# A change to a kernel

A Trainium2 kernel in raw Bass. Each change is traced through the code before it is run; then its result is given, and at the end why.

## The inputs

From the reference program:

~~~python
D_MODEL = 1024
BATCH = 1
SEQ = 512
DEPTH = 2
N_A_LAYERS = DEPTH // 2
N_B_LAYERS = DEPTH - N_A_LAYERS
SSM_EXPAND = 2
D_INNER = SSM_EXPAND * D_MODEL
SSM_HEAD_DIM = 64
SSM_HEADS = D_INNER // SSM_HEAD_DIM
SSM_GROUPS = 4
SSM_STATE = 128
CONV_WIDTH = 4
CHUNK = 256
CONV_DIM = D_INNER + 2 * SSM_GROUPS * SSM_STATE
SSM_IN_DIM = D_INNER + CONV_DIM + SSM_HEADS
MLA_HEADS = 16
QK_NOPE = 64
QK_ROPE = 32
V_HEAD = 64
Q_LORA = 384
KV_LORA = 256
ROPE_BASE = 10000.0
Q_BLOCK = 128
MLA_IN_DIM = Q_LORA + MLA_HEADS * V_HEAD
EPS = 1e-6
DEPTH_2 = 1
GRID_W = 64
CTX_LEN = 256
HEAD_DIM = 128
N_Q_HEADS = 8
N_KV_HEADS = 2
Q_PER_KV = N_Q_HEADS // N_KV_HEADS
ROPE_THETA = 10000.0
GLA_HEADS = 4
GLA_DK = D_MODEL // (2 * GLA_HEADS)
GLA_DV = D_MODEL // GLA_HEADS
GLA_GATE_RANK = 16
GLA_GATE_NORM = 16.0
GLA_CHUNK = 64
D_FF = 4 * D_MODEL
N_CTX_GROUPS = 6
D_IN = int(sum(IN_SIZES))
IN_OFFSETS = tuple(int(o) for o in np.cumsum(IN_SIZES)[:-1])
_drawn_inputs = setup_inputs
def setup_inputs(seed=0):
    out = dict(first_inputs(seed))
    for name, value in second_inputs(seed + 1).items():
        if name != "x":
            out[name + "_2"] = value
    return out
def setup_inputs(seed=0):
    import zlib
    import numpy as np
    out = dict(_drawn_inputs(seed))
    spreads = {}
    factors = {'g_pre': 4.94,
     'ssm_conv_b': 5.26,
     'ssm_g_out': 7.669,
     'kv_g_in': 8.0,
     'kv_g_latent': 8.0,
     'mla_g_q': 8.0,
     'g_final': 5.455,
     'ctx_2': 3.895,
     'c_ctx_2': 3.172,
     'norm1_2': 8.0,
     'q_norm_2': 8.0,
     'k_norm_2': 8.0,
     'w_gk_fwd_2': 5.293,
     'b_gk_fwd_2': 27.152,
     'w_gk_bwd_2': 4.656,
     'b_gk_bwd_2': 24.318,
     'gla_norm_2': 26.761,
     'norm2_2': 17.282,
     'ssm_D': 3.173}
    for name, (base, spread) in spreads.items():
        noise = np.random.default_rng([zlib.crc32(name.encode()), seed]).standard_normal(out[name].shape)
        drawn = base * np.exp(spread * noise) if base else spread * noise
        out[name] = jnp.asarray(drawn.astype(out[name].dtype))
    for name, factor in factors.items():
        out[name] = (out[name] * factor).astype(out[name].dtype)
    return out
~~~

## The kernel

This version passes the check below. Parts that the changes do not touch are left out, as marked.

~~~python
import numpy as np
import concourse.bass as bass
from concourse import mybir
from concourse.alu_op_type import AluOpType as ALU
from contextlib import ExitStack, contextmanager
F32 = mybir.dt.float32
F32R = mybir.dt.float32r
BF16 = mybir.dt.bfloat16
I32 = mybir.dt.int32
U8 = mybir.dt.uint8
ACT = mybir.ActivationFunctionType
AX = mybir.AxisListType
P = 128
T = 512
TT = T // P
D = 1024
# ... lines 17 to 34 left out
QLC, KVC = QL // P, KVL // P
QUAD = 4
CTX = 256
# ... lines 38 to 47 left out
GLH, DK, DV = 4, 128, 256
# ... lines 49 to 74 left out
ADA_STEPS = 4
# ... lines 76 to 153 left out
NORM_AT = _norm_table()
@contextmanager
def trips(eng, n):
    if n == 1:
        yield 0
    else:
        with eng.Fori(0, n) as i:
            yield i
class Steps:
    def __init__(self, eng, sem):
        self.eng, self.sem, self.n, self.base = eng, sem, 0, 0
# ... lines 165 to 167 left out
    def wait(self):
        self.eng.wait_ge(self.sem, self.base + self.n)
# ... lines 170 to 175 left out
def _build(nc, ins, out):
    KB = 1024
    ctx = ExitStack()
    with ctx:
        base = -(-nc.sbuf_base // 32) * 32
        SLAB = 222 * KB
        ctx.enter_context(nc.sbuf_tensor("slab", [P, SLAB // 4], F32))
# ... lines 183 to 196 left out
        def sem(name):
            if name not in sems:
                sems[name] = ctx.enter_context(nc.semaphore(name))
            return sems[name]
# ... lines 201 to 248 left out
        def bank(n, parts=slice(0, P), cols=slice(0, T)):
            return ps[parts, n, cols]
        ARENA, ARENA_END = 155 * KB, 208 * KB
        rows_at = fixed.at
        after = Region(ARENA_END, SLAB)
# ... lines 254 to 276 left out
        def count_ahead(eng, who):
            for name in COUNTED_AHEAD[who]:
                eng.sem_inc(sem(name), AHEAD)
# ... lines 280 to 287 left out
        def here(eng):
            eng.sem_inc(sem("waits_ended"), 1)
# ... lines 290 to 500 left out
        def split_high(act, stage, i, n, size=None):
# ... lines 502 to 504 left out
            if stage in HEAD_STAGES:
                for source, hi, _ in by_head(stage, s):
                    ins_ = nc.scalar.activation(hi, source, ACT.Copy)
                ins_.then_inc(hi_ready, 1)
                return
            nc.scalar.activation(flat(wh, s, size), flat(raw, s, size), ACT.Copy).then_inc(hi_ready, 1)
# ... lines 511 to 531 left out
        def accumulate(dst, w_hi, w_lo, x_hi, x_lo, before=None, ks=None, low=None):
# ... lines 533 to 542 left out
        def project(dst, stage, n, x_hi, x_lo, k, m, cols=None, before=None, ks=None, low=None):
            s, cols = slot(stage, n), cols or slice(0, m)
            vh, vl = flat(wh, s, k * m, k), flat(wl, s, k * m, k)
            return accumulate(dst, [vh[:, j, cols] for j in range(k)], [vl[:, j, cols] for j in range(k)],
                              [x_hi(j) for j in range(k)], [x_lo(j) for j in range(k)], before, ks,
                              None if low is None else lambda j: low(j, m))
        def done(eng, k, count=None, of=None):
            if of is not None:
                eng.wait_ge(of, count)
            eng.sem_inc(stage_done, 1)
            eng.wait_ge(stage_done, 3 * k)
# ... lines 554 to 615 left out
        def norm_high(act, name, dst, shift=None, n=T, at_=0, count=None):
            written = NORM_AT[name][2] + at_
            for j in range(count or NORM_AT[name][4]):
                act.wait_ge(norm_v_ready, written + j + 1)
                if shift is None:
                    ins = nc.scalar.activation(dst(j), normed_at_(name, written + j, n), ACT.Copy)
# ... lines 622 to 648 left out
        def norm_chunk(eng, name, at_=0):
            return lambda k: eng.wait_ge(norm_lo, NORM_AT[name][2] + at_ + k + 1)
        def norm_written(eng, name):
            eng.wait_ge(norm_lo, NORM_AT[name][2] + NORM_AT[name][4])
# ... lines 653 to 665 left out
        def load_rows(eng, sources):
            for name, col in sources:
                v = as_rows(ins[name])
                eng.dma_start(vrows[col % P:col % P + v.shape[0], col // P, :], v).then_inc(rows_in, 16)
# ... lines 670 to 676 left out
        def pe_start(pe):
# ... lines 678 to 692 left out
            for t, rows in enumerate((127, 128, 10)):
                ins_ = nc.tensor.transpose(bank(7)[:, t * P:t * P + rows], vrows[0:rows, t, :], ident[0:rows, 0:rows])
# ... lines 695 to 851 left out
        def act_start(act):
# ... lines 853 to 855 left out
            for c in range(DC):
                act.wait_ge(sem("x_turned"), c + 1)
                nc.scalar.activation(resid[:, c], bank(3 + c % 2), ACT.Copy).then_inc(sem("x_copied"), 1)
# ... lines 859 to 865 left out
        def act_mamba(act):
# ... lines 867 to 874 left out
            def take_conv(stage, i, g, n):
# ... lines 876 to 880 left out
                nc.scalar.activation(conv_in[:, n, PAD:PAD + T], bank(n % 2), ACT.Copy).then_inc(acc_free[n % 2], 1)
                split_ahead(act, stage, i, n)
            def take_ctx(c):
                act.wait_ge(sem("ctx_turned"), c // 2 + 1)
                nc.scalar.activation(ctx_f[:, c:c + 2].rearrange("p c t -> p (c t)"), bank(CTX_BANKS[c // 2]), ACT.Copy).then_inc(sem("ctx_copied"), 1)
# ... lines 886 to 962 left out
            def high(g, p):
                act.wait_ge(sem("gv_ready"), g * 4 + p + 1)
                nc.scalar.activation(bh[:, normed_at(g) + p], bank(2 + p % 2), ACT.Copy).then_inc(sem("ghi_ready"), 1)
# ... lines 966 to 977 left out
            for g in range(GROUPS - 1):
# ... lines 979 to 988 left out
                nc.scalar.activation(zs[:, 0], bank(0), ACT.Copy).then_inc(acc_free[0], 1)
# ... lines 990 to 1075 left out
        def dve_mamba(dve):
# ... lines 1077 to 1153 left out
            def modulate(m):
# ... lines 1155 to 1160 left out
                for k in range(2):
                    if k:
                        st.wait()
                    for a in range(2):
# ... lines 1165 to 1167 left out
                        else:
                            last = pair == ADA_STEPS - 1 and k == 1
                            ins_ = nc.vector.scalar_tensor_tensor(mod_part[:, block % 2, a] if last else o, w, scale, o, ALU.mult, ALU.add)
# ... lines 1171 to 1204 left out
            def heads(g):
                def take(pair):
                    take_y(pair)
                    take_gate(pair)
# ... lines 1209 to 1216 left out
                for h in range(GH):
# ... lines 1218 to 1225 left out
                    if h % 2 and h >= 3:
                        take((h - 3) // 2)
# ... lines 1228 to 1233 left out
                take(3)
# ... lines 1235 to 1337 left out
        def pe_mla(pe):
# ... lines 1339 to 1377 left out
            def project_q(u, piece, ks=range(QLC)):
                s, m = slot("mla_q", u), QLC * QUAD * NOPE
                part, cols = (slice(m, m + QLC * P), slice(0, P)) if piece == 0 else (slice(0, m), slice((piece - 1) * P, piece * P))
# ... lines 1381 to 1386 left out
                ins_ = accumulate(bank(b), [vh[:, k, cols] for k in range(QLC)], [vl[:, k, cols] for k in range(QLC)],
# ... lines 1388 to 1497 left out
        def act_mla(act):
# ... lines 1499 to 1530 left out
            def take_k(u):
                for pr in range(2):
                    act.wait_ge(sem("k_projected"), 2 * u + pr + 1)
                    nc.scalar.activation(keys[0][0:NOPE, 2 * u + pr], bank(pr, slice(0, NOPE)), ACT.Copy).then_inc(sem("k_taken"), 1)
                    nc.scalar.activation(keys[1][0:NOPE, 2 * u + pr], bank(pr, slice(NOPE, P)), ACT.Copy).then_inc(sem("k_taken"), 1)
                    act.wait_ge(sem("k_taken"), 4 * u + 2 * pr + 2)
                    act.sem_inc(acc_free[pr], 1)
            def take_q(u, piece):
                act.wait_ge(*((sem("q_projected"), 2 * u + piece + 1) if piece < 2 else (unit_done, unit("mla_q", 0, u) + 1 + CREDIT)))
                if piece == 0:
                    if u:
                        act.wait_ge(sem("q_roped"), QUAD * u)
                    nc.scalar.activation(q_rot[:], bank(0), ACT.Copy, scale=MLA_SCALE).then_inc(acc_free[0], 1)
# ... lines 1544 to 1547 left out
                nc.scalar.activation(query(h, slice(0, NOPE)), bank(b, slice(0, NOPE)), ACT.Copy, scale=MLA_SCALE).then_inc(sem("q_taken"), 1)
                nc.scalar.activation(query(h + 1, slice(0, NOPE)), bank(b, slice(NOPE, P)), ACT.Copy, scale=MLA_SCALE).then_inc(sem("q_taken"), 1)
# ... lines 1550 to 1560 left out
            def copy_turned(h, part):
# ... lines 1562 to 1565 left out
                for t in TURNS[part]:
                    ins_ = nc.scalar.activation(probs_t[h % 2][:, 0:t + 1, t * P:(t + 1) * P],
                                                bank(6 + part % 2)[:, n * P:n * P + SEEN[t]].rearrange("p (k n) -> p k n", n=P), ACT.Copy)
                    n += t + 1
                ins_.then_inc(sem("probs_copied"), 1)
            def gate_high(pair):
                act.wait_ge(sem("o_taken"), pair + 1)
                nc.scalar.activation(ah[:, pair], norm_v[:, 0], ACT.Copy).then_inc(sem("o_high"), 1)
# ... lines 1574 to 1615 left out
        def dve_mla(dve):
# ... lines 1617 to 1627 left out
            def sum_ctx():
                first, acc = NORM_AT["ctx"][1], norm_v[:, 2, 0:CTX]
                for j in range(first, first + DC):
                    dve.wait_ge(norm_sq_ready, j + 1)
                    if j > first:
                        dve.wait_ge(norm_sq_used, j)
                        nc.vector.tensor_tensor(acc, acc, norm_sq[:, j % 2, 0:CTX], ALU.add).then_inc(norm_sq_used, 1)
                    else:
                        nc.vector.tensor_copy(acc, norm_sq[:, j % 2, 0:CTX]).then_inc(norm_sq_used, 1)
# ... lines 1637 to 1841 left out
        before, before_c, total, total_e = [], [], [], []
# ... lines 1843 to 1849 left out
        MID = ("P1", "P5", "P6", "P3", "P7", "P2", "P4")
        MID_BANKS = ((2, 3), (4, 5), (2, 3), (4, 5), (2, 3), (6, 7), (2, 3))
        MID_BEGINS = (0, 1, 5)
        MID_FORMER = (-1, -4, 0, 1, 2, -2, 4)
        MID_QUARTER = ((0, 0), (1, 1), (0, 1), (0, 1), (1, 1), (0, 0), (1, 0))
        MID_SOURCE = (0, 0, 0, 3, 1, 2, 0)
        MID_UNITS = 2 * len(MID)
# ... lines 1857 to 1859 left out
        acc = at("acc", [P, TT, D], F32, 0)
# ... lines 1861 to 1869 left out
        COUNTS_ON = {"mid_high": ("exp_done", MH * TT), "mid_low": ("probs_ready", MH * TT),
                     "mid_done": ("probs_turned", 3 * MH), "quarters_summed": ("o_taken", MH // 2), "sums_ready": ("q_taken", MH),
                     "sums_high": ("probs_copied", 3 * MH), "sums_low": ("k_taken", MH)}
        def again(name, i=0, per=0, n=0):
            former, base_ = COUNTS_ON[name]
            return sem(former), i * per + (base_ + n)
        def counts(name):
            return sem(COUNTS_ON[name][0])
        def mid_unit(r, u):
            return 2 * r + u + 1
# ... lines 1880 to 1886 left out
        def mid_left(r, k, t):
            tok, late = slice(t * P, (t + 1) * P), slice(HALF + t * P, HALF + (t + 1) * P)
            return {"P1": (bh[:, k, tok], bl[:, k, tok]), "P2": (bh[:, DC // 2 + k, tok], bl[:, DC // 2 + k, tok]),
                    "P3": (sum_hi[:, S4, k, tok], sum_lo[:, S4, k, tok]), "P4": (bh[:, DC // 2 + k, late], bl[:, DC // 2 + k, late]),
                    "P5": (sum_hi[:, S1, k, tok], sum_lo[:, S1, k, tok]), "P6": (sum_hi[:, S2, k, tok], sum_lo[:, S2, k, tok]),
                    "P7": (bh[:, k, late], bl[:, k, late])}[MID[r]]
# ... lines 1893 to 1900 left out
        def pe_gqa(pe):
# ... lines 1902 to 1953 left out
            def scores(n):
# ... lines 1955 to 1966 left out
                for cols, dst in ((slice(0, T), bank(b)), (slice(T, TA), bank(b + 1)[:, 0:CTX])):
                    for k, (q, keys_) in enumerate(terms):
                        ins_ = nc.tensor.matmul(dst, q[:, j % 2, tile], keys_[:, j // QPK, cols], start=k == 0, stop=k == 2)
# ... lines 1970 to 2026 left out
        def act_gqa(act):
# ... lines 2028 to 2057 left out
            def high_k(n):
                act.wait_ge(sem("qk_ready"), k_at(n))
                nc.scalar.activation(k_hi[:, n], k_feat[:, n], ACT.Copy).then_inc(sem("qk_high"), 1)
            def high_q(j):
# ... lines 2062 to 2064 left out
                nc.scalar.activation(q_hi[:, j % 2], p_cos[:], ACT.Copy).then_inc(sem("qk_high"), 1)
# ... lines 2066 to 2072 left out
            def copy_turned(n):
# ... lines 2074 to 2076 left out
                nc.scalar.activation(g_probs_t[:, n % 2].rearrange("p k n -> p (k n)"), ps[:, 6:8].rearrange("p b n -> p (b n)")[:, 0:TA],
                                     ACT.Copy).then_inc(sem("g_copied"), 1)
            def high(j):
                act.wait_ge(sem("g_o"), TT * (j + 1))
                nc.scalar.activation(bh[:, j], bank(1), ACT.Copy).then_inc(sem("g_high"), 1)
            def stack_high(j):
                if j == 0:
                    nc.scalar.activation(wg_hi[:], wgk[:], ACT.Copy).then_inc(sem("decay_high"), 1)
                elif j == 1:
                    nc.scalar.activation(lr_s[QUARTER[1]], lr_s[QUARTER[0]].bitcast(F32), ACT.Copy).then_inc(sem("decay_high"), 1)
                elif j == 2:
                    for b in range(2):
                        act.wait_ge(acc_free[b], ACC0["lr"][b] + 2)
                    nc.scalar.activation(lr_s[QUARTER[3]], lr_s[QUARTER[2]].bitcast(F32), ACT.Copy).then_inc(sem("decay_high"), 1)
                elif j == 3:
                    nc.scalar.activation(wgs[QUARTER[2]], wg_hi[:].bitcast(F32), ACT.Copy).then_inc(sem("decay_high"), 1)
                elif j == 6:
                    act.wait_ge(sem("decay_low"), 2)
                    nc.scalar.activation(wgs[QUARTER[0]], wg_hi[:].bitcast(F32), ACT.Copy).then_inc(sem("decay_high"), 1)
            act.wait_ge(sem("lr_ctx"), 1)
            nc.scalar.activation(lr_s[QUARTER[0], T:TA], bank(1, slice(0, 32), slice(0, CTX)), ACT.Copy).then_inc(sem("decay_high"), 1)
            act.wait_ge(unit_done, unit("lr", 0, 0) + 1 + CREDIT)
            nc.scalar.activation(lr_s[QUARTER[0], 0:T], bank(0, slice(0, 32)), ACT.Copy).then_inc(sem("decay_high"), 1)
# ... lines 2100 to 2139 left out
        def dve_gqa(dve):
# ... lines 2141 to 2198 left out
            def lr_low(k, b, cols, src):
                dve.wait_ge(sem("decay_high"), k + 1)
                nc.vector.tensor_tensor(lr_s[QUARTER[2], cols], src, lr_s[QUARTER[0], cols].bitcast(F32), ALU.subtract).then_inc(acc_free[b], 1)
# ... lines 2202 to 2291 left out
        def act_branch(act, name):
            taken = sem(name + "_taken")
            late = 0
            def merged_high(c):
                nc.scalar.activation(merged_hi[:, c], merged[:, c], ACT.Copy).then_inc(sem("merged_high"), 1)
# ... lines 2297 to 2374 left out
        ORDER = (range(TT), range(TT - 1, -1, -1))
        DECAY_COLS = (slice(0, T), slice(T, TA))
        decay_bank = lambda h, c, part: bank(part if h else 4 + 2 * c + part)[:, 0:(T, CTX)[part]]
        def gla_free(eng, job, b):
            eng.wait_ge(acc_free[b], ACC0["gla"][b] + GLA_USE[job, b] + 1)
        def gla_taken(eng, job, b):
            eng.wait_ge(acc_free[b], ACC0["gla"][b] + GLA_USE[job, b] + 2)
        gla_sq = lambda h: pairs[0] if h == GLH - 1 else gated
        def gla_squares_sum(pe, h):
            last = h == GLH - 1
            pe.wait_ge(sem("gla_squared"), 2 * h + (1 if last else 2))
            pe.wait_ge(sem("level_taken"), (h + 1) * HEAD_LEVELS)
            for c in range(2 if last else 1):
                ins_ = nc.tensor.matmul(bank(5), ones[:], gla_sq(h)[:, c], start=c == 0, stop=c == 1 or not last)
            ins_.then_inc(sem("gla_sums"), 1)
        def pe_gla(pe):
            lows = {}
            def piece(job, part):
                kind, h, c = job
                if kind == "d":
                    if h:
                        gla_free(pe, job, part)
                    cols = DECAY_COLS[part]
                    nc.tensor.matmul(decay_bank(h, c, part), wgs[:, c, h * DK:(h + 1) * DK], lr_s[:, cols], start=True, stop=True).then_inc(sem("decay_in"), 1)
# ... lines 2399 to 2496 left out
        def act_gla(act):
            st = act_steps[0]
            mains = [job for job in GLA_UNITS if job[0] in "kv"]
            def evacuate(job, part):
# ... lines 2501 to 2512 left out
                if kind in "kv":
                    dst, off = (qk[s], T) if kind == "k" else (v_feat[c], 0)
                    if part == 1:
                        act.wait_ge(sem("gla_main"), mains.index(job) + 1)
                        nc.scalar.activation(dst[:, off:off + T], bank(0), ACT.Copy).then_inc(acc_free[0], 1)
                    elif part == 2:
                        act.wait_ge(unit_done, unit("gla", 0, n) + 1 + CREDIT)
                        nc.scalar.activation(dst[:, off + T:off + TA], bank(1)[:, 0:CTX], ACT.Copy).then_inc(acc_free[1], 1)
                        split_ahead(act, "gla", 0, n)
                elif part == 1:
                    act.wait_ge(unit_done, unit("gla", 0, n) + 1 + CREDIT)
                    if kind == "q":
                        nc.scalar.activation(qk[s][:, 0:T], bank(0), ACT.Copy, scale=DK ** -0.5).then_inc(acc_free[0], 1)
                    else:
                        if 0 < h < GLH - 1:
                            act.wait_ge(sem("gla_y"), 2 * h)
                        nc.scalar.activation(gos[h // 3][:, c], bank(c), ACT.Copy).then_inc(acc_free[c], 1)
# ... lines 2530 to 2568 left out
            def copy_k_hat(h, d):
# ... lines 2570 to 2572 left out
                nc.scalar.activation(k_hat_t[d][:, 0:TT].rearrange("p k n -> p (k n)"), bank(7), ACT.Copy)
                nc.scalar.activation(k_hat_t[d][:, TT:KT].rearrange("p k n -> p (k n)"), bank(6)[:, 0:CTX], ACT.Copy).then_inc(sem("k_hat_copied"), 1)
# ... lines 2575 to 2597 left out
            def high(h, cs):
                act.wait_ge(sem("gla_y"), 2 * h + cs[-1] + 1)
                ins_ = nc.scalar.activation(bh[:, 2 * h + cs[0]:2 * h + cs[-1] + 1].rearrange("p c n -> p (c n)"),
                                            gated[:, cs[0]:cs[-1] + 1].rearrange("p c n -> p (c n)"), ACT.Copy)
# ... lines 2602 to 2644 left out
        def dve_gla(dve):
# ... lines 2646 to 2688 left out
            def take(h, l):
                dve.wait_ge(sem("level_in"), h * HEAD_LEVELS + l + 2)
                dve.wait_ge(sem("level_taken"), h * HEAD_LEVELS + l + 1)
                nc.vector.copy_predicated(mix[:], level_mask[:, l].unsqueeze(1).broadcast_to([P, TT, P]),
                                          bank(5 - l % 2).rearrange("p (t n) -> p t n", n=P)).then_inc(sem("level_taken"), 1)
            def state(h, d, n):
# ... lines 2695 to 2700 left out
                else:
                    dve.wait_ge(sem("gla_state"), k - 1)
                    last = ORDER[d][n - 1]
                    nc.vector.scalar_tensor_tensor(s_state[:, d, n % 2], s_state[:, d, (n - 1) % 2], total_e[h % 2][:, d, last:last + 1],
                                                   bank(6 + d)[:, 0:DV], ALU.mult, ALU.add).then_inc(sem("gla_state"), 1)
            def copy_v(h, k):
                dve.wait_ge(sem("v_turned2"), h * 3 + k + 1)
                nc.vector.tensor_copy(vt[:, 2 * k:2 * k + 2].rearrange("p k d -> p (k d)"), bank(6 + k % 2)).then_inc(sem("vt_copied"), 1)
            def hat(h, d):
                dve.wait_ge(sem("factors"), h * 2 + d + 1)
                nc.vector.tensor_tensor(hats[d][:], hats[d][:], qk[h % 2][:], ALU.mult).then_inc(sem("k_hat_ready"), 1)
            def sum_squares(h):
                dve.wait_ge(sem("gla_squared"), 2 * h + 1)
                nc.vector.tensor_tensor(gla_sq(h)[:, 0], gla_sq(h)[:, 0], gla_sq(h)[:, 1], ALU.add).then_inc(sem("gla_squared"), 1)
            def scaled(h):
                dve.wait_ge(sem("gla_rstd"), h + 1)
                if h == GLH - 1:
                    dve.wait_ge(sem("gla_low"), 2 * h)
                for c in range(2):
                    ins_ = nc.vector.scalar_tensor_tensor(gated[:, c], bank(2 + c), V(V_GLAN + c), rstd[:], ALU.mult, ALU.mult)
                ins_.then_inc(sem("gla_scaled"), 1)
            def gate_outputs(h, cs):
                dve.wait_ge(sem("gla_scaled"), h + 1)
                dve.wait_ge(sem("gla_silu"), h + 1)
                part = slice(cs[0], cs[-1] + 1)
                nc.vector.tensor_tensor(gated[:, part], gated[:, part], gos[h // 3][:, part], ALU.mult).then_inc(sem("gla_y"), len(cs))
            def low(h, cs):
                dve.wait_ge(sem("gla_y"), 2 * h + cs[-1] + 1)
                dve.wait_ge(sem("gla_high"), 2 * h + cs[-1] + 1)
                part = slice(2 * h + cs[0], 2 * h + cs[-1] + 1)
                nc.vector.tensor_tensor(bl[:, part], gated[:, cs[0]:cs[-1] + 1], bh[:, part].bitcast(F32), ALU.subtract).then_inc(sem("gla_low"), len(cs))
            def head(h):
                more = h + 1 < GLH
                if h:
                    dve.wait_ge(sem("gla_o"), h)
                copy_v(h, 0)
                copy_v(h, 1)
                if h:
                    sum_squares(h - 1)
                gla_taken(dve, ("q", h, 0), 0)
                products(h, 0)
                distances(h, 1)
                copy_v(h, 2)
                dve.wait_ge(sem("level_in"), h * HEAD_LEVELS + 1)
                nc.vector.scalar_tensor_tensor(mix[:], bank(4).rearrange("p (t n) -> p t n", n=P), 2.0,
                                               ident[:].unsqueeze(1).broadcast_to([P, TT, P]), ALU.mult, ALU.mult).then_inc(sem("level_taken"), 1)
                hat(h, 0)
                for l in range(NL):
                    if l + 1 < NL:
                        products(h, l + 1)
                    if l == 0:
                        hat(h, 1)
                    if l + 2 < NL:
                        distances(h, l + 2)
                    elif l == NL - 2 and more:
                        distances(h + 1, 0)
                    if 2 <= l < 2 + TT:
                        for d in range(2):
                            state(h, d, l - 2)
                    take(h, l)
                    if l == 0 and h:
                        scaled(h - 1)
                    if more:
                        for d, part in {2: ((0, 0),), 3: ((0, 1),), 4: ((1, 0), (1, 1))}.get(l, ()):
                            gate_sums(h + 1, d, part)
                if h:
                    gate_outputs(h - 1, (0, 1))
                    low(h - 1, (0, 1))
            for d in range(2):
                for part in range(2):
                    gate_sums(0, d, part)
            st.wait()
            distances(0, 0)
            for h in range(GLH):
                head(h)
            scaled(GLH - 1)
            for c in range(2):
                gate_outputs(GLH - 1, (c,))
            for c in range(2):
                low(GLH - 1, (c,))
# ... lines 2781 to 2786 stand in the diff
            with trips(pe, UNITS["out"][2]) as i:
                for n in range(2):
                    low = unit_high(pe, "out", i, n)
                    pe.wait_ge(acc_free[n], i + (ACC0["out"][n] + 1))
                    project(bank(n), "out", n, chunk(merged_hi), chunk(merged_lo), DC, P, before=merged_chunk if n == 0 else None, low=low).then_inc(unit_done, 1)
            def turn_resid(k):
                t, half, b = OUT_TURNS[k]
                for c in range(DC // 2):
                    ins_ = nc.tensor.transpose(bank(b)[:, c * P:(c + 1) * P], resid[:, half * (DC // 2) + c, t * P:(t + 1) * P], ident[:])
                ins_.then_inc(sem("out_turned"), 1)
            for c in range(DC):
                ins_ = nc.tensor.matmul(bank(2 + c // 4)[:, c % 4 * P:(c % 4 + 1) * P], ones[:], gate_diag[:, c], start=True, stop=True)
            ins_.then_inc(sem("out_turned"), 1)
            for k in range(3):
                turn_resid(k)
            norm_pe_summed(pe, "norm2", norm_v[:, 1])
            pe.wait_ge(sem("out_copied"), 1)
            turn_resid(3)
            for b in range(2):
                pe.wait_ge(acc_free[b], ACC0["out"][b] + 1 + 4)
            turn_resid(4)
            stay_busy(1, 10)
            per_bank = 4
            def product(i, r):
                first, goes_on = isinstance(i, int) and i == 0, r not in MID_BEGINS
                for u in range(2):
                    vh, vl = mid_slot(r, u)
                    pe.wait_ge(*again("mid_high", i, MID_UNITS, mid_unit(r, u)))
                    if MID[r] in ("P1", "P2") and u == 0:
                        pe.wait_ge(sem("hid_low"), i * DC + DC - (MID[r] == "P1") + AHEAD)
                    elif MID[r] == "P5":
                        pe.wait_ge(*again("sums_low", i, DC // 2, MID_KS * (u + 1)))
                    for t in range(2):
                        dst = bank(MID_BANKS[r][t])
                        if u == 0 and (MID_FORMER[r] >= 0 or not first):
                            pe.wait_ge(sem("o_free"), i * MID_UNITS + 2 * MID_FORMER[r] + t + 1)
                        for n in range(MID_KS):
                            k = MID_KS * u + n
                            x_hi, x_lo = mid_left(r, k, t)
                            nc.tensor.matmul(dst, x_hi, vh[:, n], start=k == 0 and r in MID_BEGINS, stop=False, skip_group_check=goes_on)
                            nc.tensor.matmul(dst, x_lo, vh[:, n], start=False, stop=False, skip_group_check=goes_on)
                            if t == n == 0:
                                pe.wait_ge(*again("mid_low", i, len(mid_lows), mid_lows.index((r, u)) + 1))
                            ins_ = nc.tensor.matmul(dst, x_hi, vl[:, n], start=False, stop=k == DC // 2 - 1, skip_group_check=goes_on)
                        if u == 1 and t == 0:
                            ins_.then_inc(sem("out_turned"), 1)
                    ins_.then_inc(counts("mid_done"), 1)
            def block(i):
                first = isinstance(i, int) and i == 0
                if first:
                    lows = [unit_high(pe, "mlp", 0, n) for n in range(2)]
                    for n in range(2):
                        pe.wait_ge(acc_free[n], ACC0["mlp"][n] + 1)
                    ready = norm_chunk(pe, "norm2")
                    for k in range(DC + 1):
                        if k < DC:
                            done_0 = project(bank(0), "mlp", 0, chunk(ah), chunk(al), DC, P, before=ready, ks=[k], low=lows[0])
                            if k == DC - 1:
                                done_0.then_inc(unit_done, 1)
                        if k:
                            done_1 = project(bank(1), "mlp", 1, chunk(ah), chunk(al), DC, P, ks=[k - 1], low=lows[1])
                    done_1.then_inc(unit_done, 1)
                for n in range(2 if first else 0, DC):
                    if first and 4 <= n < 7:
                        if n > 4:
                            pe.wait_ge(sem("out_copied"), n - 3)
                        turn_resid(n + 1)
                    low = unit_high(pe, "mlp", i, n)
                    pe.wait_ge(acc_free[n % 2], i * per_bank + (ACC0["mlp"][n % 2] + 1 + n // 2))
                    project(bank(n % 2), "mlp", n, chunk(ah), chunk(al), DC, P, low=low).then_inc(unit_done, 1)
                if first:
                    pe.wait_ge(sem("out_copied"), 9)
                for r in range(len(MID)):
                    product(i, r)
            mlp_blocks(pe, block)
        def mlp_blocks(eng, block):
            block(0)
            with eng.Fori(1, UNITS["mlp"][2] - 1) as i:
                block(i)
            block(UNITS["mlp"][2] - 1)
        def act_end(act):
            with trips(act, UNITS["out"][2]) as i:
                for n in range(2):
                    split_ahead(act, "out", i, n)
                    act.wait_ge(acc_free[n], i + (ACC0["out"][n] + 2))
                    square_chunk(act, "norm2", col(resid, i * 2 + n), n)
            nc.scalar.preload_act_table_set(LN_EXP)
            norm_act(act, "norm2", None, D)
            norm_high(act, "norm2", chunk(ah), lambda j: mod[:, 3 * DC + j, 0:1])
            def load_quarter(i, q):
                if not (isinstance(i, int) and i == 0):
                    act.wait_ge(*again("mid_low", i, len(mid_lows)))
                    act.wait_ge(*again("quarters_summed", i, 8))
                here(act)
                k0, cols = DC // 2 * (q // 2), slice(T * (q % 2), T * (q % 2 + 1))
                src = mlp2[:, bass.ds(i, 1), k0:k0 + DC // 2, cols].rearrange("p a k n -> p (a k) n")
                act.dma_start(quarters[:, q], src).then_inc(quarter_in[q], 16)
            def mid_high(i, r, u):
                if MID[r] in ("P1", "P3", "P2"):
                    act.wait_ge(quarter_in[MID_SOURCE[r]], i * 16 + (QUARTER_FIRST + 16))
                else:
                    act.wait_ge(*again("quarters_summed", i, 8, {"P5": 1, "P7": 3, "P6": 5, "P4": 7}[MID[r]] + u))
                if r >= 2:
                    act.wait_ge(*again("mid_done", i, MID_UNITS, mid_unit(r - 2, u)))
                elif r == 1:
                    act.wait_ge(unit_done, i * DC + (unit("mlp", 0, DC - 2 + u) + 1 + CREDIT))
# ... lines 2893 to 2898 stand in the diff
                nc.scalar.activation(bh[:, m, HALF:T], sums[:, S3], ACT.Copy).then_inc(counts("sums_high"), 1)
            def hidden_square(i, n):
                act.wait_ge(acc_free[n % 2], i * 4 + (ACC0["mlp"][n % 2] + 1 + n // 2 + 1))
                act.wait_ge(sem("hid_low"), i * DC + max(n - 2, 0) + AHEAD)
                act.wait_ge(*again("sums_ready", i, 2 * DC, 4 * ((n - 3) // 2) + 4 if n >= 3 else 0))
                nc.scalar.activation(norm_v[:, n % 3], norm_sq[:, n % 2], ACT.Square).then_inc(sem("hid_ready"), 1)
            def block(i):
                for q in (0, 1, 3):
                    load_quarter(i, q)
                for n in range(DC):
                    act.wait_ge(unit_done, i * DC + (unit("mlp", 0, n) + 1 + CREDIT))
                    act.wait_ge(sem("hid_ready"), i * DC + max(n - 1, 0) + AHEAD)
                    nc.scalar.activation(norm_sq[:, n % 2], bank(n % 2), ACT.Relu).then_inc(acc_free[n % 2], 1)
                    if n < DC - 2:
                        split_ahead(act, "mlp", i, n)
                    hidden_square(i, n)
                    c, tok = hidden(n), slice(0, T if n % 2 else HALF)
                    act.wait_ge(sem("hid_ready"), i * DC + n + 1 + AHEAD)
                    nc.scalar.activation(bh[:, c, tok], norm_v[:, n % 3, tok], ACT.Copy).then_inc(sem("hid_high"), 1)
                    if n == 1:
                        for u in range(2):
                            mid_high(i, 0, u)
                    elif n == 2:
                        load_quarter(i, 2)
                    elif n >= DC - 2:
                        mid_high(i, 1, n - DC + 2)
                    if n % 2:
                        sums_high(i, n // 2)
# ... lines 2927 to 2932 stand in the diff
                        split_ahead(act, "mlp", i, n)
            mlp_blocks(act, block)
        def dve_end(dve):
            st = dve_steps[0]
            nc.vector.tensor_tensor(gate_diag[:], ident[:].unsqueeze(1).broadcast_to([P, DC, P]), mod[:, 5 * DC:6 * DC, 0:1].broadcast_to([P, DC, P]), ALU.mult)
            sums_clear(dve, "norm2")
            with trips(dve, UNITS["out"][2]) as i:
                st.enter(i, 1)
                dve.wait_ge(acc_free[1], i + (ACC0["out"][1] + 1))
                st(nc.vector.tensor_copy(gate_pair[:], mod[:, bass.ds(i * 2 + 2 * DC, 2), 0]))
                st.wait()
                for n in range(2):
                    dve.wait_ge(unit_done, i * 2 + (unit("out", 0, n) + 1 + CREDIT))
                    o = col(resid, i * 2 + n)
                    nc.vector.scalar_tensor_tensor(o, bank(n), gate_pair[:, n:n + 1], o, ALU.mult, ALU.add).then_inc(acc_free[n], 1)
                    sum_chunk(dve, "norm2", i * 2 + n, n)
            st.leave(UNITS["out"][2])
            sums_end(dve, "norm2")
            def copy_resid(k):
                t, half, b = OUT_TURNS[k]
                dve.wait_ge(sem("out_turned"), k + 2)
                nc.vector.tensor_copy(o_tok[:, t, half * T:(half + 1) * T], bank(b)).then_inc(sem("out_copied"), 1)
            dve.wait_ge(sem("out_turned"), 1)
            nc.vector.tensor_copy(gate_rows[:], ps[:, 2:4].rearrange("p b n -> p (b n)")).then_inc(sem("out_copied"), 1)
            for b in range(2):
                dve.wait_ge(acc_free[b], ACC0["out"][b] + 1 + 4)
            norm_dve(dve, "norm2", chunk(resid), lambda j: gain2[:, j:j + 1], chunk(ah), chunk(al), lambda j: mod[:, 3 * DC + j, 0:1])
            dve.wait_ge(norm_lo, NORM_AT["norm2"][2] + DC)
            copy_resid(0)
            copy_resid(1)
            COPIES = {0: (2, 3), 1: (4,), 4: (5,), 5: (6,), 6: (7,)}
            def mid_low(i, r, u):
                dve.wait_ge(*again("mid_high", i, MID_UNITS, mid_unit(r, u)))
                hi, lo = mid_slot(r, u)
                nc.vector.tensor_tensor(lo, mid_source(r, u), hi.bitcast(F32), ALU.subtract).then_inc(counts("mid_low"), 1)
            def quarter_sum(i, n, u, dst, src, read_by):
                if read_by is not None:
                    dve.wait_ge(*again("mid_low", i, len(mid_lows), mid_lows.index((read_by, u)) + 1))
                if n:
                    dve.wait_ge(*again("quarters_summed", i, 8, 2 * n))
                part = slice(MID_KS * u, MID_KS * (u + 1))
                nc.vector.tensor_tensor(quarters[:, dst, part], quarters[:, src, part], quarters[:, dst, part],
                                        ALU.subtract).then_inc(counts("quarters_summed"), 1)
            def landed(i, q):
                dve.wait_ge(quarter_in[q], i * 16 + (QUARTER_FIRST + 16))
            def hidden_sums(i, m):
                early, late = norm_v[:, 2 * m % 3], norm_v[:, (2 * m + 1) % 3]
                a11, a21, a12, a22 = early[:, 0:HALF], early[:, HALF:T], late[:, 0:HALF], late[:, HALF:T]
                dve.wait_ge(sem("hid_ready"), i * DC + 2 * m + 2 + AHEAD)
                dve.wait_ge(*again("sums_high", i, DC // 2, m))
                dve.wait_ge(*again("sums_low", i, DC // 2, m))
                ready = counts("sums_ready")
                nc.vector.tensor_tensor(sums[:, S1], a21, a22, ALU.add).then_inc(ready, 1)
                nc.vector.tensor_tensor(sums[:, S3], a11, a21, ALU.subtract).then_inc(ready, 1)
                dve.wait_ge(*again("sums_ready", i, 2 * DC, 4 * m + 1))
                nc.vector.tensor_tensor(sums[:, S2], sums[:, S1], a11, ALU.subtract).then_inc(ready, 1)
                dve.wait_ge(*again("sums_ready", i, 2 * DC, 4 * m + 3))
                nc.vector.tensor_tensor(sums[:, S4], a12, sums[:, S2], ALU.subtract).then_inc(ready, 1)
            def sums_low(i, m):
                dve.wait_ge(*again("sums_high", i, DC // 2, m + 1))
# ... lines 2993 to 3010 stand in the diff
                former = [q for q in range(r) if MID_QUARTER[q] == MID_QUARTER[r]]
                dve.wait_ge(sem("o_free"), i * MID_UNITS + (2 * former[-1] + t + 1 if former else 0))
                nc.vector.tensor_tensor(dst, dst, src, ALU.add).then_inc(sem("o_free"), 1)
            def gated_add(src, tile, cols):
                st(nc.vector.tensor_tensor(acc[:, tile, cols], src, gate_rows[:, cols], ALU.mult))
                st.wait()
                return nc.vector.tensor_tensor(o_tok[:, tile, cols], o_tok[:, tile, cols], acc[:, tile, cols], ALU.add)
            def former_blocks(i, r):
                dve.wait_ge(sem("o_free"), i * MID_UNITS)
                for t in range(2):
                    tile, cols = quarter_of(r, t)
                    st(gated_add(acc[:, tile, cols], tile, cols))
# ... lines 3023 to 3038 stand in the diff
                    if n == DC - 1:
                        mid_low(i, 1, 1)
                    c, tok = hidden(n), slice(0, T if n % 2 else HALF)
                    dve.wait_ge(sem("hid_high"), i * DC + n + 1)
                    nc.vector.tensor_tensor(bl[:, c, tok], norm_v[:, n % 3, tok], bh[:, c, tok].bitcast(F32), ALU.subtract).then_inc(sem("hid_low"), 1)
                    if n % 2:
                        sums_low(i, n // 2)
                    if isinstance(i, int) and i == 0:
# ... lines 3047 to 3053 stand in the diff
                    elif n == 4:
                        landed(i, 1)
                        for u in range(2):
                            quarter_sum(i, 0, u, 0, 1, 0)
                    elif n == 6:
                        landed(i, 3)
                        for u in range(2):
                            quarter_sum(i, 1, u, 1, 3, None)
                        mid_low(i, 1, 0)
                for u in range(2):
                    quarter_sum(i, 2, u, 0, 3, 1)
                for t in range(2):
                    taking(0, t)
                    mid_low(i, 2, t)
                for t in range(2):
                    taking(1, t)
                    mid_low(i, 3, t)
                landed(i, 2)
                for u in range(2):
                    quarter_sum(i, 3, u, 0, 2, 2)
                for t in range(2):
                    taking(2, t)
                    mid_low(i, 4, t)
                for t in range(2):
                    taking(3, t)
                    mid_low(i, 5, t)
                for t in range(2):
                    taking(4, t)
                    mid_low(i, 6, t)
                for r in (5, 6):
                    for t in range(2):
                        taking(r, t)
            mlp_blocks(dve, block)
        def sp_end(sp):
            for k, (r, t) in enumerate([(r, t) for r in (3, 4, 5, 6) for t in range(2)]):
                rows, half = MID_QUARTER[r]
                tile, cols = 2 * rows + t, slice(half * T, (half + 1) * T)
                sp.wait_ge(sem("out_copied"), 9 + k + 1)
                sp.dma_start(out[0, tile * P:(tile + 1) * P, cols], o_tok[:, tile, cols]).then_inc(stored, 16)
            sp.wait_ge(stored, 16 * 2 * TT)
        block = ctx.enter_context(nc.Block())
        @block.sync
        def _(sp):
            sp.dma_start(ident[:], ins["k_ident"]).then_inc(sem("ident_in"), 16)
            for k in range(2):
                half = slice(k * (D // 2), (k + 1) * (D // 2))
                sp.dma_start(x_tok[:, :, half], ins["x"][0].rearrange("(t p) d -> p t d", p=P)[:, :, half]).then_inc(tokens_in[k], 16)
            for stage in ("dt", "ssm_first"):
                load_unit(sp, stage, 0, 0)
            load_rows(sp, row_sources[0::2])
            sp.dma_start(ctx_tok[:], ins["ctx_2"][0].rearrange("(t p) d -> p t d", p=P)).then_inc(sem("ctx_in"), 16)
            sp.dma_start(small[:], ins["k_small"]).then_inc(sem("angle_in"), 16)
            sp.dma_start(pos_i[:], ins["positions"].broadcast_to([P, T])).then_inc(sem("angle_in"), 16)
            sp.dma_start(tables[:], ins["k_masks"]).then_inc(consts_in, 16)
            sp.dma_start(axcos[:], ins["k_axcos"]).then_inc(consts_in, 16)
            sp.dma_start(axsin[:], ins["k_axsin"]).then_inc(consts_in, 16)
            sp.dma_start(level_rows[:], ins["k_levels"]).then_inc(consts_in, 16)
            sp.dma_start(ssm_a[:, 0:1], ins["ssm_dt_bias"].rearrange("a h -> h a"), allow_slow_non_contiguous=True).then_inc(consts_in, 16)
            sp.dma_start(ssm_a[:, 1:2], ins["ssm_A_log"].rearrange("a h -> h a"), allow_slow_non_contiguous=True).then_inc(consts_in, 16)
            sp.dma_start(d_all[:], ins["ssm_D"].broadcast_to([P, NH])).then_inc(consts_in, 16)
            sp.wait_ge(sem("dve_steps"), 1)
            sp.dma_start(wgk[0:16, 0, :], ins["w_gk_fwd_2"][0]).then_inc(consts_in, 16)
            sp.dma_start(wgk[16:32, 1, :], ins["w_gk_bwd_2"][0]).then_inc(consts_in, 16)
            for stage in UNITS:
                _, per, n_trips, _ = UNITS[stage]
                with trips(sp, n_trips) as i:
                    for n in range(per):
                        if (stage, n) not in (("dt", 0), ("ssm_first", 0)):
                            load_unit(sp, stage, i, n)
            sp_end(sp)
        @block.gpsimd
        def _(pool):
            pool.sem_inc(lo_ready, LOW_PIECES * CREDIT)
            for stage in UNITS:
                _, per, n_trips, _ = UNITS[stage]
# ... lines 3129 to 3223 left out
~~~

## The check

Each version is built for the chip and then run in the instruction-level simulator with its race detector on. The run must end, and the outputs must be finite and agree with the reference within bounds. A version can fail by a data race, a semaphore race, a deadlock, NaN or inf, wrong values, a read of memory that it has not written, or a refusal by the build. The simulator fills memory that was never written with NaN and refuses most reads of bytes that still belong to an earlier tile.

## Change 1, to the kernel above

~~~diff
--- before.py
+++ after.py
@@ -2781,6 +2781,14 @@
             dve.wait_ge(sem("gla_low"), 2 * GLH)
             dve.wait_ge(acc_free[0], ACC0["branch_g"][0] + 1)
             done(dve, 6, ACC0["branch_g"][1] + 1, acc_free[1])
+        def quarter_of(r, t):
+            rows, cols = MID_QUARTER[r]
+            return 2 * rows + t, slice(cols * T, (cols + 1) * T)
+        def product_ready(eng, i, r, t):
+            if t == 0:
+                eng.wait_ge(sem("out_turned"), i * len(MID) + (9 + r + 1))
+            else:
+                eng.wait_ge(*again("mid_done", i, MID_UNITS, mid_unit(r, 1)))
         def pe_end(pe):
             def merged_chunk(k):
                 pe.wait_ge(sem("merged_low"), k + 1)
@@ -2893,6 +2901,10 @@
                 elif not (isinstance(i, int) and i == 0):
                     act.wait_ge(*again("mid_done", i, MID_UNITS, u - 1))
                 nc.scalar.activation(mid_slot(r, u)[0], mid_source(r, u), ACT.Copy).then_inc(counts("mid_high"), 1)
+            def first_take(i, r, t):
+                tile, cols = quarter_of(r, t)
+                product_ready(act, i, r, t)
+                nc.scalar.activation(acc[:, tile, cols], bank(MID_BANKS[r][t]), ACT.Copy).then_inc(sem("o_free"), 1)
             def sums_high(i, m):
                 act.wait_ge(*again("sums_ready", i, 2 * DC, 4 * m + 4))
                 nc.scalar.activation(sum_hi[:, :, m], sums[:, 0:3], ACT.Copy)
@@ -2927,6 +2939,9 @@
                 for r in range(2, len(MID)):
                     for u in range(2):
                         mid_high(i, r, u)
+                    if isinstance(i, int) and i and r < 5:
+                        for t in range(2):
+                            first_take(i, r - 2, t)
                 if not (isinstance(i, int) and i):
                     for n in range(DC - 2, DC):
                         act.wait_ge(*again("mid_done", i, MID_UNITS, mid_unit(5, n - DC + 2)))
@@ -2993,18 +3008,10 @@
                 nc.vector.tensor_tensor(sum_lo[:, :, m], sums[:, 0:3], sum_hi[:, :, m].bitcast(F32), ALU.subtract)
                 nc.vector.tensor_tensor(bl[:, m, HALF:T], sums[:, S3], bh[:, m, HALF:T].bitcast(F32),
                                         ALU.subtract).then_inc(counts("sums_low"), 1)
-            def product_ready(i, r, t):
-                if t == 0:
-                    dve.wait_ge(sem("out_turned"), i * len(MID) + (9 + r + 1))
-                else:
-                    dve.wait_ge(*again("mid_done", i, MID_UNITS, mid_unit(r, 1)))
-            def quarter_of(r, t):
-                rows, cols = MID_QUARTER[r]
-                return 2 * rows + t, slice(cols * T, (cols + 1) * T)
             def take(i, r, t):
                 tile, cols = quarter_of(r, t)
                 dst, src = acc[:, tile, cols], bank(MID_BANKS[r][t])
-                product_ready(i, r, t)
+                product_ready(dve, i, r, t)
                 if isinstance(i, int) and i == 0 and MID_QUARTER[r] not in MID_QUARTER[:r]:
                     nc.vector.tensor_copy(dst, src).then_inc(sem("o_free"), 1)
                     return
@@ -3023,16 +3030,23 @@
                     st.wait()
             def last_take(i, r, t):
                 tile, cols = quarter_of(r, t)
+                if r < 3:
+                    return
+                if r == 3:
+                    dve.wait_ge(sem("o_free"), i * MID_UNITS + 2 * r)
                 if r < len(MID) - 1:
                     take(i, r, t)
                     dve.wait_ge(sem("o_free"), i * MID_UNITS + 2 * r + t + 1)
                     gated_add(acc[:, tile, cols], tile, cols).then_inc(sem("out_copied"), 1)
                 else:
-                    product_ready(i, r, t)
+                    product_ready(dve, i, r, t)
                     gated_add(bank(MID_BANKS[r][t]), tile, cols).then_inc(sem("out_copied"), 1)
             def block(i):
                 last = isinstance(i, int) and i > 0
-                taking = lambda r, t: (last_take if last and r >= len(MID) - 4 else take)(i, r, t)
+                taking = lambda r, t: last_take(i, r, t) if last else take(i, r, t)
+                if last:
+                    for r in (6, 5, 4):
+                        former_blocks(i, r)
                 for n in range(DC):
                     if n % 2:
                         hidden_sums(i, n // 2)
@@ -3047,7 +3061,7 @@
                         for k in COPIES.get(n, ()):
                             copy_resid(k)
                     if n == 0 and last:
-                        former_blocks(i, len(MID) - 1)
+                        former_blocks(i, 3)
                     elif n == 2:
                         for u in range(2):
                             mid_low(i, 0, u)
~~~

### Trace

1. The hunks in order.
 - `quarter_of` and `product_ready` move from `dve_end` to the enclosing scope. `product_ready` gains `eng` and waits on `out_turned` or `mid_done`.
 - `act_end` gains `first_take`: ScalarE copies `bank(MID_BANKS[r][t])` into an `acc` quarter and increments `o_free`.
 - The ScalarE block calls `first_take(i, r - 2, t)` after `mid_high(i, r, *)` for r = 2, 3, 4, in the last block only.
 - The inner definitions are removed and `take` passes `dve`.
 - `last_take` returns for r < 3, waits for `o_free` at r = 3, and now serves every r in the last block.
 - `former_blocks` runs for 6, 5, 4 before the loop and for 3 at n = 0 (before: 6 only, at n = 0). It touches `acc`, `o_tok`, `gate_rows` and `st`.

2. Names. `quarter_of` uses `MID_QUARTER` and `T`. `product_ready` uses `sem`, `again`, `MID`, `MID_UNITS` and `mid_unit`. All but `T`, a module constant, are printed above `pe_gqa` in the same `_build`. `take`, `former_blocks` and `last_take` resolve them through the closure. This closes.

3. Arithmetic. Do the quarters still sum correctly? `MID_QUARTER` is r0 (0,0), r1 (1,1), r2 (0,1), r3 (0,1), r4 (1,1), r5 (0,0), r6 (1,0).
 - `former_blocks` for 6, 5, 4, 3 covers (1,0), (0,0), (1,1), (0,1): each quarter once. Each gates the old `acc` and adds it to `o_tok`.
 - `first_take` then overwrites (0,0), (1,1) and (0,1) with products 0, 1 and 2.
 - `last_take` adds 3 into (0,1), 4 into (1,1) and 5 into (0,0), gating each. r = 6 gates the bank directly into (1,0).
 - `start` is true only for r in (0, 1, 5), so bank 2 holds P1 after r0, P1+P6 after r2, and so on. Each take reads the same bank at the same stage as the former `take` did.
 The old sum was gate·(former + new); it is now gate·former + gate·new. This agrees up to rounding.

4. Does ScalarE overwrite `acc` while VectorE still gates it? `former_blocks` begins with `dve.wait_ge(sem("o_free"), i * MID_UNITS)`, which covers all VectorE takes of earlier blocks. Each tile ends in `st(gated_add(...))` and `st.wait()`, so both the multiply and the add have completed. The Trainium skill warns that the VectorE drain does not make a same-engine read after write safe; the inner `st.wait()` between multiply and add provides the wait. Later, at n = 2, VectorE runs `mid_low(i, 0, u)`, whose increment product 0 needs before its low matmuls. Product 0 raises `out_turned` and `mid_done`, and `first_take(i, 0, t)` waits for those. ScalarE also passed `quarters_summed` 5 and 6 in `mid_high(i, 2, u)`. The order is a chain of completions, for r = 1 and 2 as well.

5. PSUM reads by ScalarE. For r0, t = 0 the wait is `out_turned >= 7i + 10`. Before the blocks `out_turned` stands at 9 (one for the gate matmuls, eight from `turn_resid`), and each product adds one after its u = 1, t = 0 matmuls. So 7i + 10 is product 0's bank 2 complete. For t = 1 the wait is `mid_done` at unit 2, after bank 3's last matmul. While ScalarE reads bank 2, TensorE may write bank 3, which is another bank and so no collision by the Trainium skill's PSUM page. Product 2 writes bank 2 only after `o_free >= 14i + 1` and bank 3 after 14i + 2, exactly the increments of `first_take(0, 0)` and `(0, 1)`. Product 3 (banks 4, 5) waits 14i + 3 and + 4, product 4 waits 14i + 5 and + 6. Does VectorE read the same bank as ScalarE at once? Its first PSUM read in this tail is r = 3, after `o_free >= 14i + 6`, when all six ScalarE reads have ended.

6. Two engines now increment `o_free`. Can a wait be met by the wrong one?
 - At the last block's start the value is 14i, all by VectorE, and VectorE has waited for it. The chain of step 4 puts ScalarE's first increment after that.
 - ScalarE raises it to 14i + 1 … 14i + 6 in queue order (the Trainium skill calls this queue strict FIFO). Each successive copy also waits for its own product half.
 - VectorE's first is r = 3, t = 0, behind `if r == 3: dve.wait_ge(sem("o_free"), i * MID_UNITS + 2 * r)` = 14i + 6. It then makes 7, 8 (r3), 9, 10 (r4), 11, 12 (r5).
 - TensorE's waits: r0 at 14i − 1 and 14i; r1 at 14i − 7 and − 6; r5 at 14i − 3 and − 2; all from former blocks, and r0's wait for 14i dominates. r2, r3, r4 use 1 to 6. r6 uses 14i + 9 and + 10, which are r4's VectorE takes.
 Without the r = 3 wait, VectorE could mix with ScalarE; the wait stands before the first `take`. No ambiguity.

7. VectorE reads of `acc` written by ScalarE. r3 adds to (0,1) written by r2; r4 to (1,1) written by r1; r5 to (0,0) written by r0. All follow the 14i + 6 wait. `take` also waits: r3 at 14i + 5 + t, r4 at 14i + 3 + t, r5 at 14i + 1 + t. Then `last_take` waits 2r + t + 1: 7 for r3 t0, its own increment, before `gated_add`. r6 writes `acc` (1,0), last read by `former_blocks(i, 6)` and waited for.

8. Deadlock, tracing the tail. ScalarE: high2, take0, high3, take1, high4, take2, high5, high6. VectorE: sums2, low2, low3, sums3, low4, take3, low5, take4, low6, take5, take6.
 - high2 needs product 0 and sums2. Both come from earlier work: lows 0 and 1.
 - take0 needs product 0. Product 2 then needs take0, high2 and low2: available.
 - high3 needs product 1, which needs low1 and sums already made. take1 needs product 1. Product 3 needs high3, low3, take1.
 - high4 needs product 2 and `quarters_summed` 3 + u. take2 needs product 2. Product 4 needs high4, low4, take2.
 - VectorE's take3 needs take2 and product 3; low4 stands before it. high5 needs product 3, not take3.
 - high6 needs product 4 and sums3, made before low4. Product 5 needs low5, behind take3 only. Product 6 needs take4 and low6, which follow product 4 and high6.
 No cycle.

9. Removed waits. For r < 3 VectorE no longer waits for products 0 to 2. Did anything rely on it? `mid_low(i, 2, u)` writes a low slot that product 0 read; it waits for `mid_high(2, u)`, and ScalarE issued that behind `mid_done` of `(0, u)`. The same holds for r = 3 and r = 4. `quarter_sum(i, 3, u, 0, 2, 2)` overwrites quarter 0 after `mid_low` of (2, u), which itself follows the high copy that read it. Closed by `read_by`.

10. Stores. `sp_end` waits `out_copied >= 9 + k + 1` in order r = 3 to 6. `former_blocks` makes no `out_copied` increment, so the counts stay 9 + 8. The `o_tok` additions of `former_blocks` are waited for long before r = 3, and each later `gated_add` increments once. `gate_rows` was written in `dve_end` before the blocks, and the `st` counter is waited on by VectorE alone here, outside the dynamic loop.

11. Legality and guard. ScalarE reads fp32 PSUM and writes fp32 SBUF at 128 partitions by 512 columns, a legal form. The guard `isinstance(i, int) and i and r < 5` matches `last` in VectorE, so exactly one engine takes products 0 to 2 in every block. No buffer grows.

12. Weighing. The riskiest new access is ScalarE's write of `acc` where VectorE gated the former sum, with `o_free` shared by two incrementing engines. `st.wait()` in `former_blocks`, followed by `mid_low(i, 0, u)`, orders the first. The wait for `i * MID_UNITS + 2 * r` at r = 3 orders the second. The forecast is that the version passes.

Verdict before the run: it passes the check (chance of passing: 91 in 100).

### Result

The version passed the check. It also gave the right result on a Trainium2 chip.

## Why change 1 passed

A near version failed with a semaphore race:

~~~text
SemaphoreRace: DVE (I-17600) increments semaphore 210:o_free from 48 to 49 and is not ordered after PE (I-10534)'s wait for it >= 48, which can be met by Activation (I-14050) (incremented it to 48) and also by this update: on hardware the wait may pass after either.
~~~

From that version to this one:

~~~diff
--- before.py
+++ after.py
@@ -3033,4 +3033,6 @@
                 if r < 3:
                     return
+                if r == 3:
+                    dve.wait_ge(sem("o_free"), i * MID_UNITS + 2 * r)
                 if r < len(MID) - 1:
                     take(i, r, t)
~~~

The weakest place is `o_free` in the last block, where ScalarE and VectorE both increment it. `first_take` makes six increments. VectorE's first one, for r = 3, t = 0, must come after all six, or else after the waits that count them. The line `dve.wait_ge(sem("o_free"), i * MID_UNITS + 2 * r)` at r = 3 holds it back.

The near version lacks only that wait. There, `take(i, 3, 0)` waits on `2 * former[-1] + t + 1` with `former[-1]` = 2, an offset of 5, so it need not follow ScalarE's sixth increment. With `MID_UNITS` = 14, the message's 48 is 3·14 + 6. Likely the pair is TensorE's wait before product 4, t = 1 (`MID_FORMER[4]` = 2, offset 6), and VectorE's r = 3, t = 0 increment to 49. Arriving early, that increment could supply 48 while ScalarE still reads bank 3 in `first_take(i, 2, 1)`, and product 4 would then write the bank. That outcome on a chip is not run.

The deciding rule comes from the message: an increment that a wait did not count, but that is large enough to meet it in place of one that it counted, must be ordered after that wait or after the increments that it counted. The added wait makes ScalarE's the only increment that can reach 48. The old `acc` sums are protected by `st.wait()` in `former_blocks`, ahead of `mid_low(i, 0, u)`, which product 0 needs.

The trace in hindsight. Step 6 decided it: it named the wait at r = 3 and said that without it "VectorE could mix with ScalarE", which the near version's message confirms.

Step 5 is false in "Before the blocks `out_turned` stands at 9". It stands at 6 there: one plus `turn_resid` 0 to 4. The other three come inside block 0, before product 0, so the threshold 7i + 10 holds.

Step 3 is false for one quarter in "The old sum was gate·(former + new)". Quarter (1,0) was already split by the old `former_blocks(i, len(MID) - 1)`.

Step 9's low-slot reuse rests on `mid_slot`, whose lines are left out. The pass settles the deadlock and ordering doubts for the simulator; the chip run showed a right result.

To carry over. When part of the increments of a counting semaphore moves to a second engine, list every threshold at the handover and check that the other engine's first increment is ordered after the waits on those thresholds or waits for the full count reached by the first, not just for the count that its own data needs.
